# Two-layer encoder: dilated, latent and differential attention, convolutional gated FFN

A Trainium2 kernel in Tile, and a series of changes to it. Each change is traced through the code, then its result is given.

Layer 0 runs `mixer_ab` (four dilated-attention blocks, then four latent-attention blocks) and layer 1 runs `mixer_c` (eight differential-attention blocks); each is followed by `out_proj`, `ffn` and `ple`. Most matmul operands are split into a high and a low part, and `mm3` adds three products in PSUM. `pipeline` walks the attention items: in each slot it calls `prep()` two items ahead, `a()` (scores and softmax) one ahead, `b()` (transposes) for the current item and `c()` (values) for the last finished pair, while `Plan` inserts the projections of the next block between them. Most large tiles share tag `u` with `N_UNITS = 36` slots; PSUM is cut into four one-bank tiles of tag `b` and two two-bank tiles of tag `s`. Tile derives all semaphores from the order in which the code writes and reads each tile.

## The inputs

The reference program's inputs, by name, type and shape:

~~~text
x: float32 [1, 1024, 1024]
p: float32 [2, 1, 1024, 256]
positions: int32 [1, 1024]
ab_w_in: float32 [1, 1024, 2208]
ab_q_norm: float32 [1, 384]
ab_w_q_up: float32 [1, 384, 768]
ab_kv_norm: float32 [1, 256]
ab_w_kv_up: float32 [1, 256, 1024]
ab_w_out: float32 [1, 1024, 1024]
c_w_qkv: float32 [1, 1024, 3072]
c_lambda: float32 [1, 4, 64]
c_subln: float32 [1, 128]
c_w_out: float32 [1, 1024, 1024]
ln_mix_g: float32 [2, 1024]
ln_mix_b: float32 [2, 1024]
ffn_w_gate: float32 [2, 1024, 2816]
ffn_w_up: float32 [2, 1024, 2816]
ffn_conv_w: float32 [2, 3, 2816]
ffn_conv_b: float32 [2, 2816]
ffn_w_down: float32 [2, 2816, 1024]
ln_ffn_g: float32 [2, 1024]
ln_ffn_b: float32 [2, 1024]
ple_w_gate: float32 [2, 1024, 1024]
ple_w_proj: float32 [2, 256, 1024]
~~~

## The kernel

This version passes the check below.

~~~python
import math
from contextlib import ExitStack
import concourse.bass as bass
import concourse.tile as tile
from concourse import bass_utils, mybir
from concourse._compat import with_exitstack
F32 = mybir.dt.float32
F32R = mybir.dt.float32r
I32 = mybir.dt.int32
AF = mybir.ActivationFunctionType
ALU = mybir.AluOpType
AX = mybir.AxisListType
P = 128
NT = 8
NK = 8
NF = 22
ALPHA = 4.0 ** 0.25
LN_EPS = 1e-5
RMS_EPS = 1e-6
B_SCALE = 96.0 ** -0.5
LAM_INIT = 0.8 - 0.6 * math.exp(-0.3)
N_UNITS = 36
GRP = 2
@with_exitstack
def tile_hybrid_encoder(
    ctx: ExitStack,
    tc: tile.TileContext,
    x_in: bass.AP,
    xT_in: bass.AP,
    pT_in: bass.AP,
    pos: bass.AP,
    invf: bass.AP,
    ident_in: bass.AP,
    mask_in: bass.AP,
    w_a: bass.AP,
    w_cq: bass.AP,
    w_ckv: bass.AP,
    w_qup: bass.AP,
    w_kvup: bass.AP,
    gain_b: bass.AP,
    w_abo: bass.AP,
    w_c: bass.AP,
    lam_in: bass.AP,
    subln: bass.AP,
    w_co: bass.AP,
    ln_mg: bass.AP,
    ln_mb: bass.AP,
    ln_fg: bass.AP,
    ln_fb: bass.AP,
    w_gate: bass.AP,
    w_up: bass.AP,
    conv: bass.AP,
    w_down: bass.AP,
    w_ple: bass.AP,
    w_pp: bass.AP,
    out: bass.AP,
):
    nc = tc.nc
    cp = ctx.enter_context(tc.tile_pool(name="cp", bufs=1))
    sm = ctx.enter_context(tc.tile_pool(name="sm", bufs=6))
    up = ctx.enter_context(tc.tile_pool(name="up", bufs=N_UNITS))
    ps = ctx.enter_context(tc.tile_pool(name="ps", bufs=2, space=bass.MemoryType.PSUM))
    dr = ctx.enter_context(tc.tile_pool(name="dr", bufs=1, space=bass.MemoryType.DRAM))
    count = [0]
    def nm(s):
        count[0] += 1
        return f"{s}_{count[0]}"
    def unit(s, shape, dt=F32):
        return up.tile(shape, dt, tag="u", name=nm(s))
    def runit(s, shape):
        return unit(s, shape, F32R)
    class Region:
        def __init__(self, kb):
            self.cm = tc.tile_pool(name=nm("rg"), bufs=8 if kb == 3 else 6)
            self.pool = self.cm.__enter__()
        def tile(self, s, shape, dt=F32R):
            return self.pool.tile(shape, dt, tag="r", name=nm(s))
        def raw(self, s, shape):
            return self.pool.tile(shape, F32, tag="raw", name=nm(s), bufs=2)
        def close(self):
            self.cm.__exit__(None, None, None)
    region = [None]
    def new_region(kb):
        if region[0] is not None:
            region[0].close()
        region[0] = Region(kb)
    def rtile(s, shape, dt=F32R):
        return region[0].tile(s, shape, dt)
    def small(s, shape, dt=F32, bufs=6):
        return sm.tile(shape, dt, tag=s, name=nm(s), bufs=bufs)
    def mid1(s, shape, dt=F32, tag="nat"):
        return sm.tile(shape, dt, tag=tag, name=nm(s), bufs=3 if tag == "nat" else 2)
    def mid2(s, shape, dt=F32):
        return sm.tile(shape, dt, tag="mid2", name=nm(s), bufs=4)
    def big(s, shape, dt=F32):
        return sm.tile(shape, dt, tag="big", name=nm(s), bufs=1)
    def bank(s):
        return ps.tile([P, 512], F32, tag="b", name=nm(s), bufs=4)
    def banks2(s):
        return ps.tile([P, 1024], F32, tag="s", name=nm(s), bufs=2)
    def f32(ap):
        return ap.bitcast(F32)
    def blocks(ap):
        return ap.rearrange("p (k q) -> p k q", q=P)
    def tk(t):
        return slice((t % 4) * P, (t % 4) * P + P)
    def pool_copy(o, i):
        nc.gpsimd.tensor_scalar(o, i, 1.0, 1.0, op0=ALU.mult, op1=ALU.mult)
    def lo_part(lo, src, hi):
        nc.vector.tensor_tensor(lo, src, f32(hi), op=ALU.subtract)
    def split(raw, h, l, hi=None, lo=None):
        if hi is nc.scalar:
            nc.scalar.copy(h, raw)
        else:
            pool_copy(h, raw)
        (lo or nc.vector).tensor_tensor(l, raw, f32(h), op=ALU.subtract)
    def load_split(dram, shape, s, make=runit, hi=None, lo=None):
        r = region[0].raw(s + "r", shape)
        nc.sync.dma_start(out=r, in_=dram)
        h, l = make(s + "h", shape), make(s + "l", shape)
        split(r, h, l, hi, lo)
        return h, l
    def mm3(o, lh, ll, rh, rl, start, stop):
        nc.tensor.matmul(o, lhsT=lh, rhs=rh, start=start, stop=False)
        nc.tensor.matmul(o, lhsT=lh, rhs=rl, start=False, stop=False)
        nc.tensor.matmul(o, lhsT=ll, rhs=rh, start=False, stop=stop)
    def transpose(o, i):
        nc.tensor.transpose(o, in_=i, identity=ident)
    ident = cp.tile([P, P], F32, name="ident")
    nc.sync.dma_start(out=ident, in_=ident_in)
    ones = cp.tile([P, P], F32, name="ones")
    nc.vector.memset(ones, 1.0)
    mhalf = cp.tile([P, 1], F32, name="mhalf")
    nc.vector.memset(mhalf, -0.5)
    eps_ln = cp.tile([P, 1], F32, name="eps_ln")
    nc.vector.memset(eps_ln, LN_EPS)
    C2a = cp.tile([P, NT, 16], F32, name="C2a")
    S2a = cp.tile([P, NT, 16], F32, name="S2a")
    C2b = cp.tile([P, NT, 32], F32, name="C2b")
    S2b = cp.tile([P, NT, 32], F32, name="S2b")
    def rope_tables():
        shp = [P, NT, 24]
        post = cp.tile([P, NT], I32, name="post")
        nc.sync.dma_start(out=post, in_=pos)
        posf = cp.tile([P, NT], F32, name="posf")
        nc.vector.tensor_copy(posf, post)
        iv = cp.tile([P, 24], F32, name="iv")
        nc.sync.dma_start(out=iv, in_=invf.partition_broadcast(P))
        ang = mid1("ang", shp)
        nc.vector.tensor_tensor(
            ang, posf.unsqueeze(2).to_broadcast(shp), iv.unsqueeze(1).to_broadcast(shp), op=ALU.mult
        )
        two_pi = 2.0 * math.pi
        big_c = 12582912.0
        c1 = 6.28125
        c2 = 1.9350051879882812e-3
        c3 = two_pi - c1 - c2
        res = []
        for quarter, shift in ((0.0, 0.0), (0.25, math.pi / 2)):
            k = mid2("k", shp)
            r = mid1("r", shp)
            nc.vector.tensor_scalar(k, ang, 1.0 / two_pi, quarter, op0=ALU.mult, op1=ALU.add)
            nc.vector.tensor_scalar(k, k, big_c, None, op0=ALU.add)
            nc.vector.tensor_scalar(k, k, big_c, None, op0=ALU.subtract)
            for j, c in enumerate((c1, c2, c3)):
                nc.vector.scalar_tensor_tensor(r, k, -c, r if j else ang, op0=ALU.mult, op1=ALU.add)
            if shift:
                nc.vector.tensor_scalar(r, r, shift, None, op0=ALU.add)
            nc.vector.tensor_scalar(r, r, 3.1415925, -3.1415925, op0=ALU.min, op1=ALU.max)
            nc.scalar.activation(r, r, AF.Sin)
            res.append(r)
        sn, cs = res
        for half in range(2):
            nc.vector.tensor_copy(C2a[:, :, half * 8:half * 8 + 8], cs[:, :, 0:8])
            nc.vector.tensor_copy(C2b[:, :, half * 16:half * 16 + 16], cs[:, :, 8:24])
        nc.vector.tensor_scalar(S2a[:, :, 0:8], sn[:, :, 0:8], -1.0, None, op0=ALU.mult)
        nc.vector.tensor_copy(S2a[:, :, 8:16], sn[:, :, 0:8])
        nc.vector.tensor_scalar(S2b[:, :, 0:16], sn[:, :, 8:24], -1.0, None, op0=ALU.mult)
        nc.vector.tensor_copy(S2b[:, :, 16:32], sn[:, :, 8:24])
    def rope(src, dst, c2, s2, n, half):
        shp = [P, n, 2 * half]
        t1 = small("rope1", shp, bufs=2)
        t2 = small("rope2", shp, bufs=2)
        cb = c2.unsqueeze(1).to_broadcast(shp)
        sb = s2.unsqueeze(1).to_broadcast(shp)
        eng = nc.gpsimd
        eng.tensor_tensor(t1, src, cb, op=ALU.mult)
        eng.tensor_tensor(t2[:, :, 0:half], src[:, :, half:2 * half], sb[:, :, 0:half], op=ALU.mult)
        eng.tensor_tensor(t2[:, :, half:2 * half], src[:, :, 0:half], sb[:, :, half:2 * half], op=ALU.mult)
        if len(dst.shape) == 4:
            shp = [P, n, dst.shape[2], 2 * half]
            eng.tensor_tensor(dst, t1.unsqueeze(2).to_broadcast(shp), t2.unsqueeze(2).to_broadcast(shp), op=ALU.add)
        else:
            eng.tensor_tensor(dst, t1, t2, op=ALU.add)
    convt = cp.tile([P, 2, NF, 4], F32, name="convt")
    gain = cp.tile([P, 5], F32, name="gain")
    sub = cp.tile([P, 1], F32, name="sub")
    lam2 = cp.tile([P, 2], F32, name="lam2")
    neglam = cp.tile([P, 1], F32, name="neglam")
    def constants():
        nc.sync.dma_start(out=convt, in_=conv)
        nc.sync.dma_start(out=gain, in_=gain_b)
        nc.sync.dma_start(out=sub, in_=subln)
        nc.vector.tensor_scalar(sub, sub, 1.0 - LAM_INIT, None, op0=ALU.mult)
        lamt = mid1("lamt", [P, 4, 64])
        nc.sync.dma_start(out=lamt, in_=lam_in.partition_broadcast(P))
        for i in range(2):
            nc.vector.tensor_tensor(lamt[:, 2 * i, :], lamt[:, 2 * i, :], lamt[:, 2 * i + 1, :], op=ALU.mult)
            nc.vector.tensor_reduce(out=lam2[:, i:i + 1], in_=lamt[:, 2 * i, :], axis=AX.X, op=ALU.add)
        nc.scalar.activation(lam2, lam2, AF.Exp)
        nc.vector.tensor_tensor(neglam, lam2[:, 1:2], lam2[:, 0:1], op=ALU.subtract)
        nc.vector.tensor_scalar(neglam, neglam, LAM_INIT, None, op0=ALU.subtract)
    mix = [dr.tile([NK, P, 1024], F32, name=f"mix{i}") for i in range(2)]
    xres = dr.tile([NT, P, 1024], F32, name="xres")
    def transposed(xn, put):
        for b in range(2):
            pt = blocks(bank("xt"))
            for j in range(4):
                k = 4 * b + j
                transpose(pt[:, j, :], xn[:, k * P:(k + 1) * P])
            put(b, pt)
    class XTok:
        def __init__(self):
            self.h, self.l = [None] * NT, [None] * NT
        def put(self, t, xn):
            self.h[t] = runit("xth", [P, NK, P])
            self.l[t] = runit("xtl", [P, NK, P])
            def put(b, pt):
                h, l = self.h[t][:, 4 * b:4 * b + 4, :], self.l[t][:, 4 * b:4 * b + 4, :]
                nc.scalar.copy(h, pt)
                lo_part(l, pt, h)
            transposed(xn, put)
        def load(self, t):
            self.raw = unit("x0r", [P, NK, P])
            nc.sync.dma_start(out=self.raw, in_=xT_in[t])
        def split(self, t):
            self.h[t], self.l[t] = runit("xth", [P, NK, P]), runit("xtl", [P, NK, P])
            nc.scalar.copy(self.h[t], self.raw)
            lo_part(self.l[t], self.raw, self.h[t])
        def tok(self, k, t):
            return self.h[t][:, k, :], self.l[t][:, k, :]
    class XHalf:
        def __init__(self):
            self.h, self.l = [None] * 2, [None] * 2
        def put(self, t, xn):
            hf = t // 4
            if t % 4 == 0:
                self.h[hf] = [runit("xhh", [P, 2, 512]) for _ in range(4)]
                self.l[hf] = [runit("xhl", [P, 2, 512]) for _ in range(4)]
            def put(b, pt):
                for j in range(2):
                    h = self.h[hf][2 * b + j][:, :, tk(t)]
                    l = self.l[hf][2 * b + j][:, :, tk(t)]
                    nc.scalar.copy(h, pt[:, 2 * j:2 * j + 2, :])
                    lo_part(l, pt[:, 2 * j:2 * j + 2, :], h)
            transposed(xn, put)
        def half(self, k, hf):
            return self.h[hf][k // 2][:, k % 2, :], self.l[hf][k // 2][:, k % 2, :]
    class PT:
        def __init__(self):
            self.h = [runit("pth", [P, 4, 256]) for _ in range(2)]
            self.l = [runit("ptl", [P, 4, 256]) for _ in range(2)]
        def put(self, t, pr):
            sl = slice((t % 2) * P, (t % 2) * P + P)
            def put(b, pt):
                nc.scalar.copy(self.h[b][:, :, sl], pt)
                lo_part(self.l[b][:, :, sl], pt, self.h[b][:, :, sl])
            transposed(pr, put)
        def at(self, k):
            return self.h[k // 4][:, k % 4, :], self.l[k // 4][:, k % 4, :]
    def exp_rows(dst, s, negmax, l):
        nc.scalar.activation(dst, s, AF.Exp, bias=negmax, scale=1.0, accum_out=l)
    def av_pair(vat, odd, pt, oT, q4):
        po = bank("av")[:, 0:256]
        for k in range(NK):
            h, l = pt.at(k)
            nc.tensor.matmul(po, lhsT=vat(k), rhs=h, start=k == 0, stop=False)
            nc.tensor.matmul(po, lhsT=vat(k), rhs=l, start=False, stop=k == NK - 1)
        m, c = (slice(64, 128), slice(0, 64)) if odd else (slice(0, 64), slice(64, 128))
        tmp = mid1("avt", [P, 256], tag="avt")
        nc.scalar.copy(tmp[m, :], po[c, :])
        nc.vector.tensor_tensor(oT[m, q4 * 256:q4 * 256 + 256], po[m, :], tmp[m, :], op=ALU.add)
    class Plan:
        def __init__(self):
            self.at = {}
        def add(self, slot, place, *steps):
            self.at.setdefault((slot, place), []).extend(steps)
        def spread(self, steps, first, last):
            n = last - first + 1
            for j, step in enumerate(steps):
                self.add(first + j * n // len(steps), "mid", step)
        def run(self, slot, place):
            for step in self.at.get((slot, place), ()):
                step()
    def pipeline(items, plan):
        n = len(items)
        items[0].prep()
        items[1].prep()
        items[0].a()
        pending = None
        for i in range(n):
            plan.run(i, "first")
            if i + 2 < n:
                items[i + 2].prep()
            if i + 1 < n:
                items[i + 1].a()
            plan.run(i, "mid")
            if pending is not None:
                pending.c()
                pending = None
            items[i].b()
            if items[i].t % 2 == 1:
                pending = items[i]
            plan.run(i, "last")
        pending.c()
    class Block64:
        def __init__(self, xt, wdram, is_a):
            self.xt, self.wdram, self.is_a = xt, wdram, is_a
            self.ks, self.v, self.q = [None] * 2, [None] * 2, None
            self.nat = {}
            self.qt = {}
        def load(self):
            self.w = [load_split(self.wdram[:, 2 * i:2 * i + 2, :], [P, 2, 384], "w", rtile,
                                 nc.gpsimd if i % 2 else nc.scalar, nc.vector) for i in range(4)]
        def plan(self, plan, slot, per):
            plan.add(slot - 1, "mid", self.load)
            for t in range(NT):
                plan.add(slot + per * t, "last" if t == 0 else "mid", lambda t=t: self.project(t))
            plan.add(slot + per * (NT - 1), "mid", lambda: self.keys(NT - 2))
            plan.add(slot + per * (NT - 1), "last", lambda: self.keys(NT - 1))
        def project(self, t):
            hf = t // 4
            if t % 4 == 0:
                self.ks[hf] = runit("ks", [P, 2, 512])
                self.v[hf] = runit("v", [P, 4, 256])
                if hf == 0:
                    self.q = unit("q", [P, NT, 2, 64])
            pp = bank("pp")
            for k in range(NK):
                xh, xl = self.xt.tok(k, t)
                wh, wl = self.w[k // 2]
                mm3(pp[:, 0:384], xh, xl, wh[:, k % 2, :], wl[:, k % 2, :], k == 0, k == NK - 1)
            if t > 1:
                self.keys(t - 2)
            nat = mid1("nat", [P, 4, 64])
            nc.scalar.copy(nat, pp[:, 0:256].rearrange("p (j d) -> p j d", j=4))
            vt = self.v[hf][:, t % 4, :]
            if self.is_a:
                psv = pp[:, 256:384].rearrange("p (j d) -> p j d", j=2)
                vh = vt.rearrange("p (b d) -> p b d", d=64)[:, 0::3, :]
                vl = vt[:, 64:192].rearrange("p (b d) -> p b d", d=64)
            else:
                psv, vh, vl = pp[:, 256:384], vt[:, 0:128], vt[:, 128:256]
            nc.scalar.copy(vh, psv)
            lo_part(vl, psv, vh)
            rope(nat[:, :, 0:16], nat[:, :, 0:16], C2a[:, t, :], S2a[:, t, :], 4, 8)
            pool_copy(self.q[:, t], nat[:, 0:2, :])
            self.nat[t] = nat
        def keys(self, t):
            nat = self.nat.pop(t)
            pt = bank("kt")[:, 0:P]
            transpose(pt, nat[:, 2:4, :].rearrange("p j d -> p (j d)"))
            for j in range(2):
                h, l = (slice(0, 64), slice(64, 128)) if j == 0 else (slice(64, 128), slice(0, 64))
                ks = self.ks[t // 4][:, j, tk(t)]
                nc.scalar.copy(ks[h], pt[h])
                lo_part(ks[l], pt[h], ks[h])
        def query(self, t, js):
            n = len(js)
            q2 = mid1("q2", [P, n, 2, 64], tag="q2")
            pool_copy(q2, self.q[:, t, js[0]:js[0] + n, :].unsqueeze(2).to_broadcast([P, n, 2, 64]))
            pt = blocks(bank("qt"))
            for i in range(n):
                transpose(pt[:, i, :], q2[:, i].rearrange("p a d -> p (a d)"))
            qt = mid2("qt", [P, 2, n, P], F32R)
            nc.scalar.activation(qt[:, 0], pt[:, 0:n, :], AF.Copy, scale=0.125)
            nc.vector.scalar_tensor_tensor(qt[:, 1], pt[:, 0:n, :], 0.125, f32(qt[:, 0]), op0=ALU.mult, op1=ALU.subtract)
            return qt
        def scores(self, qt, i, j):
            s = banks2("s")
            for kh in range(2):
                for hl in range(2):
                    nc.tensor.matmul(s[:, kh * 512:kh * 512 + 512], lhsT=qt[:, hl, i, :], rhs=self.ks[kh][:, j, :],
                                     start=hl == 0, stop=hl == 1)
            return s
    class ItemA:
        def __init__(self, blk, j, t, mask, st):
            self.blk, self.j, self.t, self.mask, self.st = blk, j, t, mask, st
        def prep(self):
            self.qt = self.blk.query(self.t, [self.j])
        def a(self):
            s = self.blk.scores(self.qt, 0, self.j)
            nmx, l, mx, r = (small(x, [P, 1]) for x in ("nmx", "l", "mx", "r"))
            off = 896 - P * self.t
            e = unit("e", [P, 1024])
            nc.vector.tensor_tensor_reduce(out=e, in0=s, in1=self.mask[:, off:off + 1024], scale=1.0, scalar=-3e38,
                                           op0=ALU.add, op1=ALU.max, accum_out=mx)
            nc.vector.tensor_scalar(nmx, mx, -1.0, None, op0=ALU.mult)
            exp_rows(e, e, nmx, l)
            nc.vector.reciprocal(r, l)
            nc.gpsimd.tensor_scalar(e, e, r, 1.0, op0=ALU.mult, op1=ALU.mult)
            self.e = e
        def b(self):
            if self.t % 2 == 0:
                self.st["pt"] = PT()
            self.st["pt"].put(self.t, self.e)
            self.pt = self.st["pt"]
        def c(self):
            if self.j == 0 and self.t == 1:
                self.st["oT"] = unit("oT", [P, 1024])
            oT = self.st["oT"]
            av_pair(lambda k: self.blk.v[k // 4][:, k % 4, self.j * P:(self.j + 1) * P], self.j == 1, self.pt, oT,
                    self.t // 2)
            if self.j == 1 and self.t == NT - 1:
                self.st["sink"](oT)
    class BlockB:
        def __init__(self, cT, group, pair):
            self.cT, self.g, self.pr = cT, group, pair
            self.k = [None] * 2
            self.v = [None] * 2
            self.nat = {}
        def steps(self):
            out = []
            if self.pr % 2 == 0:
                out += [self.g.load] + [lambda t=t: self.g.project(t) for t in range(NT)]
            out.append(self.load)
            out += [lambda t=t: self.project(t) for t in range(NT)]
            out.append(lambda: self.keys(NT - 1))
            return out
        def load(self):
            self.w = self.cT.gain_split(w_kvup[self.pr], [P, 2, 256], 3, "wk")
        def project(self, t):
            hf = t // 4
            if t % 4 == 0:
                self.k[hf] = (runit("kh", [96, 2, 512]), runit("kl", [96, 2, 512]))
                self.v[hf] = runit("v", [P, 4, 256])
            pk = bank("pk")
            for k in range(2):
                ch, cl = self.cT.tok(3 + k, t)
                mm3(pk[:, 0:256], ch, cl, self.w[k][0], self.w[k][1], k == 0, k == 1)
            if t:
                self.keys(t - 1)
            rkv = self.cT.rkv[:, t:t + 1]
            nat = mid1("natk", [P, 2, 96])
            nc.scalar.activation(nat[:, :, 0:64], pk[:, 0:128].rearrange("p (j d) -> p j d", j=2), AF.Copy, scale=rkv)
            pool_copy(nat[:, :, 64:96], self.cT.kpe[:, t, :].unsqueeze(1).to_broadcast([P, 2, 32]))
            psv = pk[:, 128:256].rearrange("p (j d) -> p j d", j=2)
            vt = self.v[hf][:, t % 4, :]
            vh = vt.rearrange("p (b d) -> p b d", d=64)[:, 0::3, :]
            vl = vt[:, 64:192].rearrange("p (b d) -> p b d", d=64)
            nc.scalar.activation(vh, psv, AF.Copy, scale=rkv)
            nc.vector.scalar_tensor_tensor(vl, psv, rkv, f32(vh), op0=ALU.mult, op1=ALU.subtract)
            self.nat[t] = nat
        def keys(self, t):
            nat = self.nat.pop(t)
            pt = blocks(bank("kt"))
            for j in range(2):
                transpose(pt[0:96, j, :], nat[:, j, :])
            h, l = (x[:, :, tk(t)] for x in self.k[t // 4])
            nc.scalar.copy(h, pt[0:96, 0:2, :])
            lo_part(l, pt[0:96, 0:2, :], h)
    class GroupB:
        def __init__(self, cT, g):
            self.cT, self.g = cT, g
            self.q = [None] * 4
        def load(self):
            self.w = (self.cT.gain_split(w_qup[self.g, :, 0:2, :], [P, 2, 384], 0, "wq")
                      + self.cT.gain_split(w_qup[self.g, :, 2:3, :], [P, 1, 384], 2, "wq"))
        def project(self, t):
            if t % 2 == 0:
                self.q[t // 2] = unit("q", [P, 2, 4, 96])
            pq = bank("pq")
            for k in range(3):
                ch, cl = self.cT.tok(k, t)
                mm3(pq[:, 0:384], ch, cl, self.w[k][0], self.w[k][1], k == 0, k == 2)
            q = self.q[t // 2][:, t % 2]
            nc.scalar.activation(q, pq[:, 0:384].rearrange("p (h d) -> p h d", h=4), AF.Copy,
                                 scale=self.cT.rq[:, t:t + 1])
            rope(q[:, :, 64:96], q[:, :, 64:96], C2b[:, t, :], S2b[:, t, :], 4, 16)
    class ItemB:
        def __init__(self, blk, j, t, st):
            self.blk, self.j, self.t, self.st = blk, j, t, st
        def prep(self):
            t = self.t
            pt = bank("qt")[0:96, 0:P]
            transpose(pt, self.blk.g.q[t // 2][:, t % 2, 2 * (self.blk.pr % 2) + self.j, :])
            qt = mid2("qt", [96, 2, P], F32R)
            nc.scalar.copy(qt[:, 0], pt)
            lo_part(qt[:, 1], pt, qt[:, 0])
            self.qt = qt
        def a(self):
            s = banks2("s")
            for kh in range(2):
                h, l = self.blk.k[kh]
                mm3(s[:, kh * 512:kh * 512 + 512], self.qt[:, 0], self.qt[:, 1], h[:, self.j, :], l[:, self.j, :],
                    True, True)
            nmx, l, r = (small(x, [P, 1]) for x in ("nmx", "l", "r"))
            nc.vector.tensor_reduce(out=nmx, in_=s, axis=AX.X, op=ALU.max, negate=True)
            e = unit("e", [P, 1024])
            exp_rows(e, s, nmx, l)
            nc.vector.reciprocal(r, l)
            nc.gpsimd.tensor_scalar(e, e, r, 1.0, op0=ALU.mult, op1=ALU.mult)
            self.e = e
        b = ItemA.b
        c = ItemA.c
    class Latent:
        def __init__(self, xt):
            self.xt = xt
            self.rq = cp.tile([P, NT], F32, name="rq")
            self.rkv = cp.tile([P, NT], F32, name="rkv")
            self.kpe = region[0].pool.tile([P, NT, 32], F32, tag="kpe", name="kpe", bufs=1)
            self.cq, self.ckv = [None] * 4, [None] * 2
            self.late = None
        def gain_split(self, dram, shape, k0, s):
            r = region[0].raw(s + "r", shape)
            nc.sync.dma_start(out=r, in_=dram)
            h, l = rtile(s + "h", shape), rtile(s + "l", shape)
            for k in range(shape[1]):
                gk = gain[:, k0 + k:k0 + k + 1]
                nc.gpsimd.tensor_scalar(h[:, k, :], r[:, k, :], gk, 1.0, op0=ALU.mult, op1=ALU.mult)
                nc.vector.scalar_tensor_tensor(l[:, k, :], r[:, k, :], gk, f32(h[:, k, :]), op0=ALU.mult, op1=ALU.subtract)
            return [(h[:, k, :], l[:, k, :]) for k in range(shape[1])]
        def tok(self, k, t):
            if k < 3:
                return tuple(x[:, t % 2, k, :] for x in self.cq[t // 2])
            return tuple(x[:, t % 4, k - 3, :] for x in self.ckv[t // 4])
        def load(self, n, dram):
            self.w = [load_split(dram[:, 2 * i:2 * i + 2, :], [P, 2, n], "wb", rtile) for i in range(4)]
        def steps(self):
            out = [lambda: self.load(384, w_cq)]
            out += [lambda t=t: self.project(t, 384) for t in range(NT)]
            out += [lambda: self.load(288, w_ckv)]
            out += [lambda t=t: self.project(t, 288) for t in range(NT)]
            out += [self.turn]
            return out
        def project(self, t, n):
            isq = n == 384
            width, kk = (384, 3) if isq else (256, 2)
            per = 2 if isq else 4
            store = self.cq if isq else self.ckv
            if t % per == 0:
                store[t // per] = (runit("ch", [P, per, kk, P]), runit("cl", [P, per, kk, P]))
            pp = bank("pb")
            for k in range(NK):
                xh, xl = self.xt.tok(k, t)
                wh, wl = self.w[k // 2]
                mm3(pp[:, 0:n], xh, xl, wh[:, k % 2, :], wl[:, k % 2, :], k == 0, k == NK - 1)
            self.turn()
            nb = mid2("nb", [P, 384])
            ss = small("ss", [P, 1])
            nc.scalar.copy(nb[:, 0:n], pp[:, 0:n])
            junk = mid2("junk", [P, 384])
            nc.scalar.activation(junk[:, 0:width], nb[:, 0:width], AF.Square, accum_out=ss)
            nc.gpsimd.tensor_scalar(ss, ss, 1.0 / width, RMS_EPS, op0=ALU.mult, op1=ALU.add)
            if isq:
                nc.gpsimd.tensor_tensor(ss, ss, mhalf, op=ALU.pow)
                nc.gpsimd.tensor_scalar(self.rq[:, t:t + 1], ss, B_SCALE, 1.0, op0=ALU.mult, op1=ALU.mult)
            else:
                nc.gpsimd.tensor_tensor(self.rkv[:, t:t + 1], ss, mhalf, op=ALU.pow)
                rope(nb[:, 256:288].unsqueeze(1), self.kpe[:, t:t + 1, :], C2b[:, t, :], S2b[:, t, :], 1, 16)
            self.late = nb, kk, [x[:, t % per] for x in store[t // per]]
        def turn(self):
            if self.late is None:
                return
            nb, kk, (h, l) = self.late
            self.late = None
            pt = blocks(bank("ct"))
            for j in range(kk):
                transpose(pt[:, j, :], nb[:, j * P:(j + 1) * P])
            nc.scalar.copy(h, pt[:, 0:kk, :])
            lo_part(l, pt[:, 0:kk, :], h)
    class ItemC:
        def __init__(self, blk, t, st):
            self.blk, self.t, self.st = blk, t, st
        def prep(self):
            self.qt = self.blk.query(self.t, [0, 1])
        def a(self):
            l = small("l2", [P, 2])
            es = []
            for j in range(2):
                s = self.blk.scores(self.qt, j, j)
                nmx = small("nmx", [P, 1])
                nc.vector.tensor_reduce(out=nmx, in_=s, axis=AX.X, op=ALU.max, negate=True)
                e = unit("e", [P, 1024])
                exp_rows(e, s, nmx, l[:, j:j + 1])
                es.append(e)
            r = small("r2", [P, 2])
            nc.vector.reciprocal(r, l)
            nc.vector.tensor_tensor(r[:, 1:2], r[:, 1:2], neglam, op=ALU.mult)
            nc.gpsimd.tensor_scalar(es[0], es[0], r[:, 0:1], 1.0, op0=ALU.mult, op1=ALU.mult)
            nc.vector.scalar_tensor_tensor(es[0], es[1], r[:, 1:2], es[0], op0=ALU.mult, op1=ALU.add)
            self.e = es[0]
        b = ItemA.b
        def c(self):
            oT = self.st["oT"]
            po = bank("av")[:, 0:256]
            for k in range(NK):
                h, l = self.pt.at(k)
                vk = self.blk.v[k // 4][:, k % 4, :]
                mm3(po, vk[:, 0:128], vk[:, 128:256], h, l, k == 0, k == NK - 1)
            q4 = self.t // 2
            nc.scalar.copy(oT[:, q4 * 256:q4 * 256 + 256], po)
            if self.t == NT - 1:
                self.st["sink"](oT)
    class LN:
        def __init__(self, g, b):
            gb = big("lngb", [P, 2, 1024])
            self.g, self.b = gb[:, 0, :], gb[:, 1, :]
            nc.sync.dma_start(out=self.g, in_=g.partition_broadcast(P))
            nc.sync.dma_start(out=self.b, in_=b.partition_broadcast(P))
        def __call__(self, x, last=False):
            st = small("st", [P, 2, 6], bufs=3)
            mv = small("mv", [P, 2], bufs=3)
            rs = small("rs", [P, 1], bufs=3)
            for i in range(2):
                nc.vector.bn_stats(out=st[:, i, :], in_=x[:, i * 512:i * 512 + 512])
            nc.vector.bn_aggr(out=mv, in_=st)
            nc.gpsimd.tensor_scalar(rs, mv[:, 1:2], 1.0, LN_EPS, op0=ALU.mult, op1=ALU.add)
            nc.gpsimd.tensor_tensor(rs, rs, mhalf, op=ALU.pow)
            nc.vector.tensor_scalar(x, x, mv[:, 0:1], rs, op0=ALU.subtract, op1=ALU.mult)
            nc.vector.tensor_tensor(x, x, self.g, op=ALU.mult)
            (nc.vector if last else nc.gpsimd).tensor_tensor(x, x, self.b, op=ALU.add)
    def out_weights(wdram):
        w = []
        return w, [lambda: new_region(4)] + [
            lambda k=k: w.append(load_split(wdram[k], [P, 1024], "wo", rtile if k < 3 else runit)) for k in range(NK)]
    def mixer_ab(xt):
        mask = big("mask", [P, 1920])
        st = {}
        last = {}
        def sink(i):
            def f(oT):
                if i < 7:
                    nc.sync.dma_start(out=mix[0][i], in_=oT)
                last["oT"] = oT
            return f
        ablk = [Block64(xt, w_a[i], True) for i in range(4)]
        new_region(3)
        xt.load(0)
        ablk[0].load()
        for t in range(NT):
            if t:
                xt.load(t)
            if t == 1:
                constants()
            if t == 5:
                nc.sync.dma_start(out=mask, in_=mask_in)
            xt.split(t)
            ablk[0].project(t)
        ablk[0].keys(NT - 2)
        ablk[0].keys(NT - 1)
        cT = Latent(xt)
        grp = [GroupB(cT, g) for g in range(2)]
        bblk = [BlockB(cT, grp[i // 2], i) for i in range(4)]
        items, plan = [], Plan()
        for i in range(4):
            sti = {"sink": sink(i)}
            items += [ItemA(ablk[i], j, t, mask, sti) for j in range(2) for t in range(NT)]
            if i < 3:
                ablk[i + 1].plan(plan, 16 * i - 1, 2)
            else:
                plan.spread(cT.steps() + bblk[0].steps(), 16 * i, 16 * i + 13)
        for i in range(4):
            sti = {"sink": sink(4 + i)}
            items += [ItemB(bblk[i], j, t, sti) for j in range(2) for t in range(NT)]
            if i < 3:
                plan.spread(bblk[i + 1].steps(), 64 + 16 * i, 64 + 16 * i + 13)
            else:
                w, steps = out_weights(w_abo)
                plan.spread(steps, 64 + 16 * i, 64 + 16 * i + 14)
        ablk[1].load()
        ablk[1].project(0)
        pipeline(items, plan)
        return w, last["oT"]
    def mixer_c(xt):
        new_region(3)
        oT2 = big("oT2", [P, 2, 1024])
        last = {}
        def sink(i):
            def f(oT):
                if i < 7:
                    nc.sync.dma_start(out=mix[1][i], in_=oT)
                last["oT"] = oT
            return f
        blk = [Block64(xt, w_c[i], False) for i in range(8)]
        blk[0].load()
        for t in range(NT):
            blk[0].project(t)
        blk[0].keys(NT - 2)
        blk[0].keys(NT - 1)
        items, plan = [], Plan()
        for i in range(8):
            sti = {"sink": sink(i), "oT": oT2[:, i % 2, :] if i < 7 else unit("oT", [P, 1024])}
            items += [ItemC(blk[i], t, sti) for t in range(NT)]
            if i < 7:
                blk[i + 1].plan(plan, 8 * i - 1, 1)
            else:
                w, steps = out_weights(w_co)
                plan.spread(steps, 8 * i, 8 * i + 6)
        blk[1].load()
        blk[1].project(0)
        pipeline(items, plan)
        return w, last["oT"]
    def out_proj(i, w, oT, xsrc, xt):
        ln = LN(ln_mg[i], ln_mb[i])
        xns, m = [], {}
        def load(t):
            if t == NT:
                return
            mr = region[0].raw("mr", [P, NK, P])
            nc.sync.dma_start(out=mr[:, 0:7, :], in_=mix[i].rearrange("k p q -> p k q")[:, 0:7, t * P:(t + 1) * P])
            nc.scalar.copy(mr[:, 7, :], oT[:, t * P:(t + 1) * P])
            if i == 1:
                for a, b in ((0, 4), (4, 7), (7, 8)):
                    sq = mid2("sq", [P, b - a, P])
                    nc.scalar.activation(sq, mr[:, a:b], AF.Square)
                    pss = blocks(bank("ss"))[:, 0:b - a, :]
                    nc.tensor.matmul(pss, lhsT=ones, rhs=sq, start=True, stop=True)
                    nc.scalar.activation(sq, pss, AF.Ln, bias=eps_ln, scale=1.0 / 128)
                    nc.scalar.activation(sq, sq, AF.Exp, scale=-0.5)
                    nc.vector.scalar_tensor_tensor(mr[:, a:b], mr[:, a:b], sub, sq, op0=ALU.mult, op1=ALU.mult)
            mh, ml = runit("mh", [P, NK, P]), runit("ml", [P, NK, P])
            for a, b in ((0, 7), (7, 8)):
                split(mr[:, a:b], mh[:, a:b], ml[:, a:b])
            m[t] = mh, ml
        def linear(t):
            mh, ml = m.pop(t)
            xr = unit("xn", [P, 1024])
            nc.sync.dma_start(out=xr, in_=xsrc[t])
            for n in range(2):
                sl = slice(512 * n, 512 * n + 512)
                po = bank("po")
                for k in range(NK):
                    mm3(po, mh[:, k, :], ml[:, k, :], w[k][0][:, sl], w[k][1][:, sl], k == 0, k == NK - 1)
                nc.vector.scalar_tensor_tensor(xr[:, sl], xr[:, sl], ALPHA, po, op0=ALU.mult, op1=ALU.add)
            xns.append(xr)
        load(0)
        for t in range(NT):
            load(t + 1)
            linear(t)
            if t:
                xt.put(t - 1, xns[t - 1])
            ln(xns[t], t == NT - 1)
        return xns, lambda: xt.put(NT - 1, xns[NT - 1])
    def ffn(i, xt, xns, late, prefetch):
        w = {}
        def load(m):
            if m < 2 * NF:
                w[m] = load_split((w_gate, w_up)[m % 2][i, m // 2], [P, NK, P], "wf", rtile)
        def linear(m, dst):
            wh, wl = w.pop(m)
            for hf in range(2):
                if m == 0 and hf == 1:
                    late()
                for k in range(NK):
                    xh, xl = xt.half(k, hf)
                    mm3(dst[:, hf * 512:hf * 512 + 512], wh[:, k, :], wl[:, k, :], xh, xl, k == 0, k == NK - 1)
        def down(group, first):
            for t in range(NT):
                for n in range(2):
                    sl = slice(512 * n, 512 * n + 512)
                    po = bank("pd")
                    for a, (gh, gl, wd) in enumerate(group):
                        mm3(po, gh[:, t * P:(t + 1) * P], gl[:, t * P:(t + 1) * P], wd[0][:, sl], wd[1][:, sl],
                            a == 0, a == len(group) - 1)
                    if first:
                        nc.vector.scalar_tensor_tensor(xns[t][:, sl], xns[t][:, sl], ALPHA, po,
                                                       op0=ALU.mult, op1=ALU.add)
                    else:
                        nc.vector.tensor_tensor(xns[t][:, sl], xns[t][:, sl], po, op=ALU.add)
        load(0)
        load(1)
        group, ready = [], None
        c2 = big("c", [P, 2, 1024])
        done = 0
        for f in range(NF):
            load(2 * f + 2)
            pa = banks2("pa")
            linear(2 * f, pa)
            if ready is not None:
                down(ready, done == 0)
                done += 1
                ready = None
            c = c2[:, f % 2, :]
            cw = convt[:, i, f, :]
            nc.scalar.activation(c, pa, AF.Identity, bias=cw[:, 3:4], scale=cw[:, 1:2])
            nc.vector.scalar_tensor_tensor(c[:, 1:1024], pa[:, 0:1023], cw[:, 0:1], c[:, 1:1024],
                                           op0=ALU.mult, op1=ALU.add)
            nc.vector.scalar_tensor_tensor(c[:, 0:1023], pa[:, 1:1024], cw[:, 2:3], c[:, 0:1023],
                                           op0=ALU.mult, op1=ALU.add)
            load(2 * f + 3)
            pu = banks2("pu")
            linear(2 * f + 1, pu)
            wd = load_split(w_down[i, f], [P, 1024], "wd")
            nc.scalar.activation(c, c, AF.Gelu_apprx_tanh)
            nc.vector.tensor_tensor(c, c, pu, op=ALU.mult)
            gh, gl = runit("gh", [P, 1024]), runit("gl", [P, 1024])
            nc.scalar.copy(gh, c)
            lo_part(gl, c, gh)
            group.append((gh, gl, wd))
            if len(group) == GRP or f == NF - 1:
                ready, group = group, []
        prefetch()
        down(ready, False)
    def ple_weights(i):
        w, wp = [], []
        def load():
            for k in range(2):
                wp.append(load_split(w_pp[i, k], [P, 1024], "wp", rtile, nc.scalar, nc.gpsimd))
            for k in range(NK):
                w.append(load_split(w_ple[i, k], [P, 1024], "wg", rtile if k < 1 else runit, nc.scalar,
                                    nc.gpsimd if k % 2 else nc.vector))
        return w, wp, load
    def ple(i, w, wp, xns, sink):
        ln = LN(ln_fg[i], ln_fb[i])
        st = {}
        def norm(t):
            if t == NT:
                return
            pr = mid1("pr", [P, 2, P])
            nc.sync.dma_start(out=pr, in_=pT_in[i, :, :, t * P:(t + 1) * P])
            prh, prl = mid1("prh", [P, 2, P], F32R, "q2"), mid1("prl", [P, 2, P], F32R, "avt")
            split(pr, prh, prl)
            ln(xns[t], t == 0)
            st[t] = prh, prl
        def turn(t):
            if t == NT:
                return
            tt = XTok()
            tt.put(t, xns[t])
            st[t] += (tt,)
        def linear(t):
            prh, prl, tt = st.pop(t)
            xn = xns[t]
            sg = unit("sg", [P, 1024])
            for n in range(2):
                sl = slice(512 * n, 512 * n + 512)
                pe = bank("pe")
                for k in range(2):
                    mm3(pe, prh[:, k, :], prl[:, k, :], wp[k][0][:, sl], wp[k][1][:, sl], k == 0, k == 1)
                pg = bank("pg")
                for k in range(NK):
                    xh, xl = tt.tok(k, t)
                    mm3(pg, xh, xl, w[k][0][:, sl], w[k][1][:, sl], k == 0, k == NK - 1)
                nc.scalar.activation(sg[:, sl], pg, AF.Sigmoid)
                nc.vector.tensor_tensor(sg[:, sl], sg[:, sl], pe, op=ALU.mult)
                nc.gpsimd.tensor_tensor(xn[:, sl], xn[:, sl], sg[:, sl], op=ALU.add)
        norm(0)
        turn(0)
        for t in range(NT):
            norm(t + 1)
            linear(t)
            turn(t + 1)
            if t:
                sink(t - 1, xns[t - 1])
        sink(NT - 1, xns[NT - 1])
    xt = XTok()
    rope_tables()
    for i in range(2):
        if i == 0:
            w, oT = mixer_ab(xt)
        else:
            tc.keep_in_program_order(nc.scalar.preload_act_table_set("natural_log_exp_and_others"))
            w, oT = mixer_c(xt)
        xh = XHalf()
        xns, late = out_proj(i, w, oT, x_in if i == 0 else xres, xh)
        w, wp, load = ple_weights(i)
        ffn(i, xh, xns, late, load)
        if i == 0:
            xt = XTok()
            def sink(t, xn):
                nc.sync.dma_start(out=xres[t], in_=xn)
                xt.put(t, xn)
        else:
            def sink(t, xn):
                nc.sync.dma_start(out=out[t], in_=xn)
        ple(i, w, wp, xns, sink)
    region[0].close()
_INVF_A = [1.0, 0.193922758102417, 0.03760603070259094, 0.00729266507551074, 0.001414213445968926,
           0.00027424818836152554, 5.3182957344688475e-05, 1.0313385246263351e-05]
_INVF_B = [1.0, 0.44036662578582764, 0.193922758102417, 0.08539710193872452, 0.03760603070259094,
           0.016560440883040428, 0.00729266507551074, 0.0032114461064338684, 0.001414213445968926,
           0.0006227724370546639, 0.00027424818836152554, 0.00012076974235242233, 5.3182957344688475e-05,
           2.3419997887685895e-05, 1.0313385246263351e-05, 4.541670477919979e-06]
def _layout(inputs):
    import numpy as np
    g = {k: np.asarray(v) for k, v in inputs.items()}
    a = {}
    x = g["x"][0]
    a["x"] = x.reshape(8, 128, 1024)
    a["xT"] = x.reshape(8, 128, 8, 128).transpose(0, 3, 2, 1)
    a["pT"] = g["p"][:, 0].transpose(0, 2, 1).reshape(2, 2, 128, 1024).transpose(0, 2, 1, 3)
    a["pos"] = g["positions"][0].reshape(8, 128).T
    a["invf"] = np.array(_INVF_A + _INVF_B, np.float32)
    a["ident"] = np.eye(128, dtype=np.float32)
    d = np.arange(1920)[None, :] - 896 - np.arange(128)[:, None]
    cnt = ((abs(d) <= 64).astype(int) + ((abs(d) <= 256) & (d % 4 == 0)) + ((abs(d) <= 1024) & (d % 16 == 0)))
    a["mask"] = np.where(cnt > 0, np.log(np.maximum(cnt, 1)), -1e30).astype(np.float32)
    def ktiles(w):
        return w.reshape(-1, 128, w.shape[-1])
    wi = g["ab_w_in"][0]
    blocks = []
    for pr in range(4):
        s = slice(128 * pr, 128 * pr + 128)
        blocks.append(np.concatenate([wi[:, 0:512][:, s], wi[:, 512:1024][:, s], wi[:, 1024:1536][:, s]], 1))
    a["w_a"] = np.stack([ktiles(b).transpose(1, 0, 2) for b in blocks])
    a["w_cq"] = ktiles(wi[:, 1536:1920]).transpose(1, 0, 2)
    a["w_ckv"] = ktiles(wi[:, 1920:2208]).transpose(1, 0, 2)
    a["w_qup"] = g["ab_w_q_up"][0].reshape(3, 128, 2, 384).transpose(2, 1, 0, 3)
    kv = g["ab_w_kv_up"][0].reshape(2, 128, 4, 2, 2, 64).transpose(2, 1, 0, 4, 3, 5)
    a["w_kvup"] = kv.reshape(4, 128, 2, 256)
    a["gain_b"] = np.concatenate([g["ab_q_norm"][0].reshape(3, 128), g["ab_kv_norm"][0].reshape(2, 128)]).T
    a["w_abo"] = ktiles(g["ab_w_out"][0])
    wc = g["c_w_qkv"][0]
    a["w_c"] = np.stack([
        ktiles(np.concatenate([wc[:, o + 128 * h:o + 128 * h + 128] for o in (0, 1024, 2048)], 1)).transpose(1, 0, 2)
        for h in range(8)])
    a["lam"] = g["c_lambda"][0]
    a["subln"] = g["c_subln"][0].reshape(128, 1)
    a["w_co"] = ktiles(g["c_w_out"][0])
    for n, k in (("ln_mg", "ln_mix_g"), ("ln_mb", "ln_mix_b"), ("ln_fg", "ln_ffn_g"), ("ln_fb", "ln_ffn_b")):
        a[n] = g[k]
    for n, k in (("w_gate", "ffn_w_gate"), ("w_up", "ffn_w_up")):
        a[n] = g[k].reshape(2, 8, 128, 22, 128).transpose(0, 3, 2, 1, 4)
    cw = np.concatenate([g["ffn_conv_w"], g["ffn_conv_b"][:, None, :]], 1)
    a["conv"] = cw.reshape(2, 4, 22, 128).transpose(3, 0, 2, 1)
    a["w_down"] = g["ffn_w_down"].reshape(2, 22, 128, 1024)
    a["w_ple"] = g["ple_w_gate"].reshape(2, 8, 128, 1024)
    a["w_pp"] = g["ple_w_proj"].reshape(2, 2, 128, 1024)
    return {k: np.ascontiguousarray(v) for k, v in a.items()}
def kernel(**inputs):
    import concourse.bacc as _bacc
    import concourse.tile as _tile
    from concourse import mybir as _mybir
    from concourse.bass_utils import run_bass_kernel_spmd as _run
    nc = _bacc.Bacc("TRN2", target_bir_lowering=False, num_devices=1)
    arrays, args = {}, []
    for name, a in _layout(inputs).items():
        arrays[f"in_{name}_dram"] = a
        args.append(nc.dram_tensor(f"in_{name}_dram", a.shape, _mybir.dt.from_np(a.dtype), kind="ExternalInput").ap())
    args.append(nc.dram_tensor("out_0_dram", (8, 128, 1024), F32, kind="ExternalOutput").ap())
    with _tile.TileContext(nc) as tc:
        tile_hybrid_encoder(tc, *args)
    r = _run(nc, [arrays], core_ids=[0])
    return r.results[0]["out_0_dram"].reshape(1, 1024, 1024)
~~~

## The check

Each version is built for the chip and then run in the instruction-level simulator with its race detector on. The run must end, and the outputs must be finite and agree with the reference within bounds. A version can fail by a data race (a PSUM bank conflict among them), a semaphore race, a deadlock, NaN or inf, wrong values, a read of memory that it has not written, or a refusal by the build. The simulator fills memory that was never written with NaN and refuses most reads of bytes that still belong to an earlier tile. Tile gives a tile its slot at its first write; tiles of one tag take their slots in the order in which the code first writes them, while other ready work may be reordered; a deadlock over slots is found when the kernel is built.

## Change 1, to the kernel above

~~~diff
--- before.py
+++ after.py
@@ -657,7 +657,7 @@
             sti = {"sink": sink(i)}
             items += [ItemA(ablk[i], j, t, mask, sti) for j in range(2) for t in range(NT)]
             if i < 3:
-                ablk[i + 1].plan(plan, 16 * i - 1, 2)
+                ablk[i + 1].plan(plan, max(1, 16 * i - 1), 2)
             else:
                 plan.spread(cT.steps() + bblk[0].steps(), 16 * i, 16 * i + 13)
         for i in range(4):
~~~

The change raises the first plan slot of `ablk[1]` from -1 to 1, so its planned load and all eight projections fall on slots the pipeline visits, beside the explicit `ablk[1].load()` and `ablk[1].project(0)`. Two things are to be checked: whether every column of `ablk[1].ks` is written before `items[16].a()` reads it, and whether running `load` and `project(0)` twice leaves `w`, `nat` and `ks` consistent.

`ItemA.a()` calls `self.blk.scores(self.qt, 0, self.j)`, whose matmuls take `rhs=self.ks[kh][:, j, :]`, all 512 columns of both `ks` tiles. With slot 1 and `per` 2, `project(t)` falls on slot 1 + 2t: `project(4)`, which allocates `ks[1]`, on 9, `project(6)` on 13, `project(7)` on 15. Since `project(t)` calls `self.keys(t - 2)`, only `keys(0)` to `keys(4)` precede slot 15, and of `ks[1]` only columns 0:128 are written. In slot 15 `items[i + 1].a()`, here `items[16].a()`, stands before `plan.run(i, "mid")`, which holds `keys(5)` and `keys(6)`; `keys(7)` is in "last".

The second `load` rebinds `self.w`, and the second `project(0)` rebinds `ks[0]`, `v[0]`, `q` and `nat[0]` together, so that place is consistent.

`ks[1]` takes its `u` slot at its first write, in slot 13. Slots released earlier are reused, such as those of the `pth` tiles that `pending.c()` last reads in slot 12. The `kh` 1 matmuls therefore read columns 128:512 while they still hold an earlier tile's bytes.

Verdict: it reads memory that it has not written, or goes out of bounds.

Result: the version read memory that it had not written, or went out of bounds.

~~~text
RuntimeError: Attempt to read data for sbuf tensor ks_291_1282 (id: 245) accessed memory that's potentially conflicting with
  - pth_311_1382 (line 69, id: 258)
~~~

## Change 2, to the kernel above

~~~diff
--- before.py
+++ after.py
@@ -280,39 +280,34 @@
         tmp = mid1("avt", [P, 256], tag="avt")
         nc.scalar.copy(tmp[m, :], po[c, :])
         nc.vector.tensor_tensor(oT[m, q4 * 256:q4 * 256 + 256], po[m, :], tmp[m, :], op=ALU.add)
-    class Plan:
-        def __init__(self):
-            self.at = {}
-        def add(self, slot, place, *steps):
-            self.at.setdefault((slot, place), []).extend(steps)
-        def spread(self, steps, first, last):
-            n = last - first + 1
-            for j, step in enumerate(steps):
-                self.add(first + j * n // len(steps), "mid", step)
-        def run(self, slot, place):
-            for step in self.at.get((slot, place), ()):
-                step()
-    def pipeline(items, plan):
+    def pipeline(items, fill):
         n = len(items)
         items[0].prep()
         items[1].prep()
         items[0].a()
         pending = None
         for i in range(n):
-            plan.run(i, "first")
             if i + 2 < n:
                 items[i + 2].prep()
             if i + 1 < n:
                 items[i + 1].a()
-            plan.run(i, "mid")
+            fill(i)
             if pending is not None:
                 pending.c()
                 pending = None
             items[i].b()
             if items[i].t % 2 == 1:
                 pending = items[i]
-            plan.run(i, "last")
         pending.c()
+    def spread(steps, first, last):
+        n = max(1, last - first + 1)
+        state = [0]
+        def fill(i):
+            want = len(steps) if i >= last else (max(0, i - first + 1) * len(steps)) // n
+            while state[0] < want:
+                steps[state[0]]()
+                state[0] += 1
+        return fill
     class Block64:
         def __init__(self, xt, wdram, is_a):
             self.xt, self.wdram, self.is_a = xt, wdram, is_a
@@ -320,14 +315,14 @@
             self.nat = {}
             self.qt = {}
         def load(self):
-            self.w = [load_split(self.wdram[:, 2 * i:2 * i + 2, :], [P, 2, 384], "w", rtile,
-                                 nc.gpsimd if i % 2 else nc.scalar, nc.vector) for i in range(4)]
-        def plan(self, plan, slot, per):
-            plan.add(slot - 1, "mid", self.load)
+            self.w = [load_split(self.wdram[:, 2 * i:2 * i + 2, :], [P, 2, 384], "w", rtile, lo=nc.gpsimd) for i in range(4)]
+        def steps(self):
+            out = []
             for t in range(NT):
-                plan.add(slot + per * t, "last" if t == 0 else "mid", lambda t=t: self.project(t))
-            plan.add(slot + per * (NT - 1), "mid", lambda: self.keys(NT - 2))
-            plan.add(slot + per * (NT - 1), "last", lambda: self.keys(NT - 1))
+                out.append(lambda t=t: self.project(t))
+            out.append(lambda: self.keys(NT - 2))
+            out.append(lambda: self.keys(NT - 1))
+            return out
         def project(self, t):
             hf = t // 4
             if t % 4 == 0:
@@ -652,25 +647,23 @@
         cT = Latent(xt)
         grp = [GroupB(cT, g) for g in range(2)]
         bblk = [BlockB(cT, grp[i // 2], i) for i in range(4)]
-        items, plan = [], Plan()
+        items, fills = [], []
         for i in range(4):
             sti = {"sink": sink(i)}
             items += [ItemA(ablk[i], j, t, mask, sti) for j in range(2) for t in range(NT)]
             if i < 3:
-                ablk[i + 1].plan(plan, 16 * i - 1, 2)
+                fills.append(spread([ablk[i + 1].load] + ablk[i + 1].steps(), 16 * i, 16 * i + 13))
             else:
-                plan.spread(cT.steps() + bblk[0].steps(), 16 * i, 16 * i + 13)
+                fills.append(spread(cT.steps() + bblk[0].steps(), 16 * i, 16 * i + 13))
         for i in range(4):
             sti = {"sink": sink(4 + i)}
             items += [ItemB(bblk[i], j, t, sti) for j in range(2) for t in range(NT)]
             if i < 3:
-                plan.spread(bblk[i + 1].steps(), 64 + 16 * i, 64 + 16 * i + 13)
+                fills.append(spread(bblk[i + 1].steps(), 64 + 16 * i, 64 + 16 * i + 13))
             else:
                 w, steps = out_weights(w_abo)
-                plan.spread(steps, 64 + 16 * i, 64 + 16 * i + 14)
-        ablk[1].load()
-        ablk[1].project(0)
-        pipeline(items, plan)
+                fills.append(spread(steps, 64 + 16 * i, 64 + 16 * i + 14))
+        pipeline(items, lambda i: fills[i // 16](i))
         return w, last["oT"]
     def mixer_c(xt):
         new_region(3)
@@ -684,22 +677,18 @@
             return f
         blk = [Block64(xt, w_c[i], False) for i in range(8)]
         blk[0].load()
-        for t in range(NT):
-            blk[0].project(t)
-        blk[0].keys(NT - 2)
-        blk[0].keys(NT - 1)
-        items, plan = [], Plan()
+        for f in blk[0].steps():
+            f()
+        items, fills = [], []
         for i in range(8):
             sti = {"sink": sink(i), "oT": oT2[:, i % 2, :] if i < 7 else unit("oT", [P, 1024])}
             items += [ItemC(blk[i], t, sti) for t in range(NT)]
             if i < 7:
-                blk[i + 1].plan(plan, 8 * i - 1, 1)
+                fills.append(spread([blk[i + 1].load] + blk[i + 1].steps(), 8 * i, 8 * i + 6))
             else:
                 w, steps = out_weights(w_co)
-                plan.spread(steps, 8 * i, 8 * i + 6)
-        blk[1].load()
-        blk[1].project(0)
-        pipeline(items, plan)
+                fills.append(spread(steps, 8 * i, 8 * i + 6))
+        pipeline(items, lambda i: fills[i // 8](i))
         return w, last["oT"]
     def out_proj(i, w, oT, xsrc, xt):
         ln = LN(ln_mg[i], ln_mb[i])
~~~

The change replaces `Plan` with `spread` closures that `pipeline` calls once per item, and drops the early load and first projection of each mixer's second block. Two things are to be checked: whether each block's `q`, `ks` and `v` are written before its first `prep()`, `a()` and `c()` read them, and whether the new step order keeps live tiles of tag `u` within `N_UNITS` slots.

In `mixer_ab` an A block has 11 steps over 14 slots, and `want` is k·11//14 in its k-th slot. `load` falls on 16i+1, `project(0)` on 16i+2, `keys(7)` on 16i+13; the next block's first `prep()` is in slot 16i+14, its `a()` in 16i+15, its `c()` in 16i+18. The 38 latent steps end in slot 61, and `items[64].prep()` is in 62. In `mixer_c` k·11//7 gives 1, 3, 4, 6, 7, 9, 11: `project(0)` falls on 8i+1, both closing `keys` on 8i+6. The `prep()` in 8i+6 precedes `fill(i)` but reads only row 0 of `q`; `a()` comes in 8i+7. First blocks finish before `pipeline`, so every read follows its write.

For tag `u`, an A block holds 16 `xt` tiles, 5 + 5 of two blocks, 4 of `PT`, 2 `e`, 1 `oT`: 33. The peak is the write of `cq[3]` in slot 51: 16 + 5 + 8 + 4 + 2 + 1 = 36. `ckv[0]` follows once two `xt` pairs are read out, at 34. B blocks reach 35, `mixer_c` 33. All fit 36 slots.

Verdict: it passes the check.

Result: the version passed the check.

## Change 3, on top of change 2

~~~diff
--- before.py
+++ after.py
@@ -94,8 +94,12 @@
         return sm.tile(shape, dt, tag="mid2", name=nm(s), bufs=4)
     def big(s, shape, dt=F32):
         return sm.tile(shape, dt, tag="big", name=nm(s), bufs=1)
-    def bank(s):
-        return ps.tile([P, 512], F32, tag="b", name=nm(s), bufs=4)
+    def bank(s, tag="x"):
+        return ps.tile([P, 512], F32, tag=tag, name=nm(s), bufs=2 if tag == "x" else 1)
+    turns = [0]
+    def any_bank(s):
+        turns[0] += 1
+        return bank(s, "xyxz"[turns[0] % 4])
     def banks2(s):
         return ps.tile([P, 1024], F32, tag="s", name=nm(s), bufs=2)
     def f32(ap):
@@ -271,7 +275,7 @@
     def exp_rows(dst, s, negmax, l):
         nc.scalar.activation(dst, s, AF.Exp, bias=negmax, scale=1.0, accum_out=l)
     def av_pair(vat, odd, pt, oT, q4):
-        po = bank("av")[:, 0:256]
+        po = bank("av", "z")[:, 0:256]
         for k in range(NK):
             h, l = pt.at(k)
             nc.tensor.matmul(po, lhsT=vat(k), rhs=h, start=k == 0, stop=False)
@@ -314,10 +318,11 @@
             self.ks, self.v, self.q = [None] * 2, [None] * 2, None
             self.nat = {}
             self.qt = {}
-        def load(self):
-            self.w = [load_split(self.wdram[:, 2 * i:2 * i + 2, :], [P, 2, 384], "w", rtile, lo=nc.gpsimd) for i in range(4)]
+            self.w = []
+        def load(self, i):
+            self.w.append(load_split(self.wdram[:, 2 * i:2 * i + 2, :], [P, 2, 384], "w", rtile, nc.scalar, nc.gpsimd))
         def steps(self):
-            out = []
+            out = [lambda i=i: self.load(i) for i in range(4)]
             for t in range(NT):
                 out.append(lambda t=t: self.project(t))
             out.append(lambda: self.keys(NT - 2))
@@ -330,7 +335,7 @@
                 self.v[hf] = runit("v", [P, 4, 256])
                 if hf == 0:
                     self.q = unit("q", [P, NT, 2, 64])
-            pp = bank("pp")
+            pp = bank("pp", "y")
             for k in range(NK):
                 xh, xl = self.xt.tok(k, t)
                 wh, wl = self.w[k // 2]
@@ -429,7 +434,7 @@
             if t % 4 == 0:
                 self.k[hf] = (runit("kh", [96, 2, 512]), runit("kl", [96, 2, 512]))
                 self.v[hf] = runit("v", [P, 4, 256])
-            pk = bank("pk")
+            pk = bank("pk", "y")
             for k in range(2):
                 ch, cl = self.cT.tok(3 + k, t)
                 mm3(pk[:, 0:256], ch, cl, self.w[k][0], self.w[k][1], k == 0, k == 1)
@@ -464,7 +469,7 @@
         def project(self, t):
             if t % 2 == 0:
                 self.q[t // 2] = unit("q", [P, 2, 4, 96])
-            pq = bank("pq")
+            pq = bank("pq", "y")
             for k in range(3):
                 ch, cl = self.cT.tok(k, t)
                 mm3(pq[:, 0:384], ch, cl, self.w[k][0], self.w[k][1], k == 0, k == 2)
@@ -535,7 +540,7 @@
             store = self.cq if isq else self.ckv
             if t % per == 0:
                 store[t // per] = (runit("ch", [P, per, kk, P]), runit("cl", [P, per, kk, P]))
-            pp = bank("pb")
+            pp = bank("pb", "y")
             for k in range(NK):
                 xh, xl = self.xt.tok(k, t)
                 wh, wl = self.w[k // 2]
@@ -588,7 +593,7 @@
         b = ItemA.b
         def c(self):
             oT = self.st["oT"]
-            po = bank("av")[:, 0:256]
+            po = bank("av", "z")[:, 0:256]
             for k in range(NK):
                 h, l = self.pt.at(k)
                 vk = self.blk.v[k // 4][:, k % 4, :]
@@ -632,7 +637,8 @@
         ablk = [Block64(xt, w_a[i], True) for i in range(4)]
         new_region(3)
         xt.load(0)
-        ablk[0].load()
+        for i in range(4):
+            ablk[0].load(i)
         for t in range(NT):
             if t:
                 xt.load(t)
@@ -652,7 +658,7 @@
             sti = {"sink": sink(i)}
             items += [ItemA(ablk[i], j, t, mask, sti) for j in range(2) for t in range(NT)]
             if i < 3:
-                fills.append(spread([ablk[i + 1].load] + ablk[i + 1].steps(), 16 * i, 16 * i + 13))
+                fills.append(spread(ablk[i + 1].steps(), 16 * i, 16 * i + 13))
             else:
                 fills.append(spread(cT.steps() + bblk[0].steps(), 16 * i, 16 * i + 13))
         for i in range(4):
@@ -676,7 +682,6 @@
                 last["oT"] = oT
             return f
         blk = [Block64(xt, w_c[i], False) for i in range(8)]
-        blk[0].load()
         for f in blk[0].steps():
             f()
         items, fills = [], []
@@ -684,7 +689,7 @@
             sti = {"sink": sink(i), "oT": oT2[:, i % 2, :] if i < 7 else unit("oT", [P, 1024])}
             items += [ItemC(blk[i], t, sti) for t in range(NT)]
             if i < 7:
-                fills.append(spread([blk[i + 1].load] + blk[i + 1].steps(), 8 * i, 8 * i + 6))
+                fills.append(spread(blk[i + 1].steps(), 8 * i, 8 * i + 6))
             else:
                 w, steps = out_weights(w_co)
                 fills.append(spread(steps, 8 * i, 8 * i + 6))
@@ -718,7 +723,7 @@
             nc.sync.dma_start(out=xr, in_=xsrc[t])
             for n in range(2):
                 sl = slice(512 * n, 512 * n + 512)
-                po = bank("po")
+                po = bank("po", "yz"[n])
                 for k in range(NK):
                     mm3(po, mh[:, k, :], ml[:, k, :], w[k][0][:, sl], w[k][1][:, sl], k == 0, k == NK - 1)
                 nc.vector.scalar_tensor_tensor(xr[:, sl], xr[:, sl], ALPHA, po, op0=ALU.mult, op1=ALU.add)
@@ -748,7 +753,7 @@
             for t in range(NT):
                 for n in range(2):
                     sl = slice(512 * n, 512 * n + 512)
-                    po = bank("pd")
+                    po = any_bank("pd")
                     for a, (gh, gl, wd) in enumerate(group):
                         mm3(po, gh[:, t * P:(t + 1) * P], gl[:, t * P:(t + 1) * P], wd[0][:, sl], wd[1][:, sl],
                             a == 0, a == len(group) - 1)
@@ -827,7 +832,7 @@
                 pe = bank("pe")
                 for k in range(2):
                     mm3(pe, prh[:, k, :], prl[:, k, :], wp[k][0][:, sl], wp[k][1][:, sl], k == 0, k == 1)
-                pg = bank("pg")
+                pg = bank("pg", "yz"[n])
                 for k in range(NK):
                     xh, xl = tt.tok(k, t)
                     mm3(pg, xh, xl, w[k][0][:, sl], w[k][1][:, sl], k == 0, k == NK - 1)
~~~

The change divides the four-slot PSUM tag `b` into `x` with two slots and `y` and `z` with one each, and loads `Block64` weights in four separate steps. Two things are to be checked: whether each `y` or `z` tile can be released before the next tile of its tag is first written, and whether all four entries of `self.w` exist before `project(0)` reads them.

PSUM has eight banks, and the tags take 2 (`x`) + 1 (`y`) + 1 (`z`) + 2·2 (`s`) = 8. A `pp` tile in `y` is read by the `nat` copy, the `vh` copy and `lo_part` of its own `project(t)`; the only other PSUM tile written between is `kt`, of tag `x`. `pk` has the same `kt` between, and `pq` none. `Latent.project` runs `self.turn()` before reading its `y` tile, and that takes `ct` from `x`. `av` in `z` is fully read before `c()` returns. `out_proj` puts its two `po` tiles in `y` and `z`, so both matmul groups can finish and release `mh` and `ml` even while `xr` waits for a slot. `any_bank` tiles and `pg` are read in their own iteration. No `y` or `z` tile needs a later one of its own tag for its release.

`self.w` starts empty and `load(i)` appends one pair. `steps()` lists four loads before `project(0)`: 14 steps over 14 slots in `mixer_ab`, two per slot over 7 in `mixer_c`. `ablk[0]` loops over the four loads; `blk[0]` runs `steps()`. Four pairs fill the region's eight `r` slots, and the last `keys` still precedes the next block's `a()`.

Verdict: it passes the check.

Result: the version passed the check.

## Change 4, to the kernel above

~~~diff
--- before.py
+++ after.py
@@ -711,14 +711,14 @@
             nc.sync.dma_start(out=mr[:, 0:7, :], in_=mix[i].rearrange("k p q -> p k q")[:, 0:7, t * P:(t + 1) * P])
             nc.scalar.copy(mr[:, 7, :], oT[:, t * P:(t + 1) * P])
             if i == 1:
+                sq = unit("sq", [P, NK, P])
                 for a, b in ((0, 4), (4, 7), (7, 8)):
-                    sq = mid2("sq", [P, b - a, P])
-                    nc.scalar.activation(sq, mr[:, a:b], AF.Square)
+                    nc.scalar.activation(sq[:, a:b], mr[:, a:b], AF.Square)
                     pss = blocks(bank("ss"))[:, 0:b - a, :]
-                    nc.tensor.matmul(pss, lhsT=ones, rhs=sq, start=True, stop=True)
-                    nc.scalar.activation(sq, pss, AF.Ln, bias=eps_ln, scale=1.0 / 128)
-                    nc.scalar.activation(sq, sq, AF.Exp, scale=-0.5)
-                    nc.vector.scalar_tensor_tensor(mr[:, a:b], mr[:, a:b], sub, sq, op0=ALU.mult, op1=ALU.mult)
+                    nc.tensor.matmul(pss, lhsT=ones, rhs=sq[:, a:b], start=True, stop=True)
+                    nc.scalar.activation(sq[:, a:b], pss, AF.Ln, bias=eps_ln, scale=1.0 / 128)
+                    nc.scalar.activation(sq[:, a:b], sq[:, a:b], AF.Exp, scale=-0.5)
+                    nc.vector.scalar_tensor_tensor(mr[:, a:b], mr[:, a:b], sub, sq[:, a:b], op0=ALU.mult, op1=ALU.mult)
             mh, ml = runit("mh", [P, NK, P]), runit("ml", [P, NK, P])
             for a, b in ((0, 7), (7, 8)):
                 split(mr[:, a:b], mh[:, a:b], ml[:, a:b])
@@ -806,10 +806,9 @@
         w, wp = [], []
         def load():
             for k in range(2):
-                wp.append(load_split(w_pp[i, k], [P, 1024], "wp", rtile, nc.scalar, nc.gpsimd))
+                wp.append(load_split(w_pp[i, k], [P, 1024], "wp", rtile))
             for k in range(NK):
-                w.append(load_split(w_ple[i, k], [P, 1024], "wg", rtile if k < 1 else runit, nc.scalar,
-                                    nc.gpsimd if k % 2 else nc.vector))
+                w.append(load_split(w_ple[i, k], [P, 1024], "wg", rtile if k < 1 else runit))
         return w, wp, load
     def ple(i, w, wp, xns, sink):
         ln = LN(ln_fg[i], ln_fb[i])
@@ -819,7 +818,7 @@
                 return
             pr = mid1("pr", [P, 2, P])
             nc.sync.dma_start(out=pr, in_=pT_in[i, :, :, t * P:(t + 1) * P])
-            prh, prl = mid1("prh", [P, 2, P], F32R, "q2"), mid1("prl", [P, 2, P], F32R, "avt")
+            prh, prl = mid1("prh", [P, 2, P], F32R), mid1("prl", [P, 2, P], F32R)
             split(pr, prh, prl)
             ln(xns[t], t == 0)
             st[t] = prh, prl
@@ -856,6 +855,23 @@
         sink(NT - 1, xns[NT - 1])
     xt = XTok()
     rope_tables()
+    convt = cp.tile([P, 2, NF, 4], F32, name="convt")
+    nc.sync.dma_start(out=convt, in_=conv)
+    gain = cp.tile([P, 5], F32, name="gain")
+    nc.sync.dma_start(out=gain, in_=gain_b)
+    sub = cp.tile([P, 1], F32, name="sub")
+    nc.sync.dma_start(out=sub, in_=subln)
+    nc.vector.tensor_scalar(sub, sub, 1.0 - LAM_INIT, None, op0=ALU.mult)
+    lamt = mid1("lamt", [P, 4, 64])
+    nc.sync.dma_start(out=lamt, in_=lam_in.partition_broadcast(P))
+    lam2 = cp.tile([P, 2], F32, name="lam2")
+    neglam = cp.tile([P, 1], F32, name="neglam")
+    for i in range(2):
+        nc.vector.tensor_tensor(lamt[:, 2 * i, :], lamt[:, 2 * i, :], lamt[:, 2 * i + 1, :], op=ALU.mult)
+        nc.vector.tensor_reduce(out=lam2[:, i:i + 1], in_=lamt[:, 2 * i, :], axis=AX.X, op=ALU.add)
+    nc.scalar.activation(lam2, lam2, AF.Exp)
+    nc.vector.tensor_tensor(neglam, lam2[:, 1:2], lam2[:, 0:1], op=ALU.subtract)
+    nc.vector.tensor_scalar(neglam, neglam, LAM_INIT, None, op0=ALU.subtract)
     for i in range(2):
         if i == 0:
             w, oT = mixer_ab(xt)
~~~

The change puts `sq` in one unit tile, moves `prh` and `prl` to tag `nat`, uses default split engines in `ple_weights`, and sets up the constants again after `rope_tables()`. Two things are to be checked: whether three `nat` slots suffice for `pr`, `prh` and `prl` with `norm(t + 1)` ahead of `linear(t)`, and whether `constants()` leaves the rebound `convt`, `gain`, `sub` and `neglam` correct.

Tag `nat` is first written in the order `pr`, `prh`, `prl` of `norm(0)`, then the same of `norm(1)`. `pr` is read only by `split`, so the second `pr` takes the first one's slot. The second `prh` then finds three held slots: the new `pr` and the old `prh` and `prl`. Those two are released by the `pe` matmuls of `linear(0)`, which need the old pair, `wp` and a `b` bank; the rest of `linear(0)` needs `tt`, `w` and a `u` slot. None of it reads a tile of `norm(1)`, so it runs while that `prh` waits, and both slots come free. Each later t repeats this with three slots.

`constants()` is a nested function, so it and the readers in `ffn`, `gain_split`, `ItemC` and `out_proj` see the rebound names. The first-bound tiles were never written and hold no slot. When `mixer_ab` calls `constants()`, the DMA rewrites all of `sub` before the multiply, so 1 − `LAM_INIT` is applied once; `convt` and `gain` are reloaded, and `lam2` and `neglam` are recomputed from a fresh `lamt`. All values are correct.

In layer 1 each `sq` now takes a `u` slot. At its tightest, in `load(7)`, 10 `w`, 1 `oT`, 2 of `m[6]`, 6 `xn` and 16 `XHalf` tiles make 35, so `sq` is the 36th. `oT` and `sq` are then both read out without needing a later tile, which makes room for `mh` and `ml`.

Verdict: it passes the check.

Result: the version passed the check.
